# A change to a kernel

A Trainium2 kernel in raw Bass. Each change is traced through the code before it is run; then its result is given, and at the end why.

## The inputs

From the reference program:

~~~python
D_MODEL = 1024
BATCH = 1
SEQ = 256
DEPTH = 2
DEC_BATCH = 8
DEC_SEQ = 8
PAST_LEN = 1024
PAGE_SIZE = 128
N_EVEN = (DEPTH + 1) // 2
N_ODD = DEPTH // 2
HEAD_DIM = 64
BLK = 128
RMS_EPS = 1e-6
NEG = -1e30
A_Q_HEADS = D_MODEL // 128
A_KV_HEADS = A_Q_HEADS // 4
A_GQA = A_Q_HEADS // A_KV_HEADS
A_WINDOW = 128
A_Q_W = A_Q_HEADS * HEAD_DIM
A_KV_W = A_KV_HEADS * HEAD_DIM
B_WIDTH = D_MODEL // 2
B_GROUP_CH = 16
B_GROUPS = B_WIDTH // B_GROUP_CH
B_STATE = 64
C_WIDTH = D_MODEL // 2
C_BLOCKS = 8
C_BLOCK_W = C_WIDTH // C_BLOCKS
C_CONV = 4
C_POWER = 8.0
D_PAIRS = ((128, 1), (512, 4), (2048, 16))
D_N_GROUPS = 3
D_HEADS_PER = 4
D_QKV_W = D_N_GROUPS * D_HEADS_PER * HEAD_DIM
D_OUT_W = D_HEADS_PER * HEAD_DIM
T5_BUCKETS = 32
T5_MAX_DIST = 2048
T5_HEADS = A_Q_HEADS + D_N_GROUPS * D_HEADS_PER
MOE_GROUPS = 4
MOE_PER_GROUP = 4
MOE_EXPERTS = MOE_GROUPS * MOE_PER_GROUP
MOE_TOPK = 2
MOE_FF = 256
EVEN_IN = A_Q_W + 2 * A_KV_W + B_WIDTH
EVEN_OUT = A_Q_W + B_WIDTH
~~~

The reference program's inputs, by name, type and shape:

~~~text
x_prompt: float32 [1, 256, 1024]
x_sample: float32 [8, 8, 1024]
cache_a_kv: float32 [1, 8, 128, 2, 2, 64]
state_b: float32 [1, 8, 32, 64, 2]
state_c_h: float32 [1, 8, 512]
state_c_conv: float32 [1, 8, 3, 512]
cache_d_g0: float32 [1, 8, 128, 2, 4, 64]
cache_d_g1: float32 [1, 8, 512, 2, 4, 64]
cache_d_g2: float32 [1, 8, 1024, 2, 4, 64]
rel_table: float32 [32, 20]
norm_mix: float32 [2, 1024]
norm_ffn: float32 [2, 1024]
norm_final: float32 [1024]
w_in_even: float32 [1, 1024, 1280]
w_out_even: float32 [1, 1024, 1024]
sinks_a: float32 [1, 8]
s5_a_re: float32 [1, 32, 64]
s5_a_im: float32 [1, 32, 64]
s5_log_dt: float32 [1, 32]
s5_b_re: float32 [1, 32, 64, 16]
s5_b_im: float32 [1, 32, 64, 16]
s5_c_re: float32 [1, 32, 16, 64]
s5_c_im: float32 [1, 32, 16, 64]
s5_d: float32 [1, 512]
s5_glu_w: float32 [1, 512, 512]
s5_glu_b: float32 [1, 512]
w_in_odd: float32 [1, 1024, 3328]
w_out_odd: float32 [1, 768, 1024]
conv_w: float32 [1, 4, 512]
conv_b: float32 [1, 512]
gate_a_w: float32 [1, 8, 64, 64]
gate_a_b: float32 [1, 512]
gate_x_w: float32 [1, 8, 64, 64]
gate_x_b: float32 [1, 512]
lru_lambda: float32 [1, 512]
moe_router_g: float32 [2, 1024, 4]
moe_router_g_b: float32 [2, 4]
moe_router_e: float32 [2, 1024, 16]
moe_router_e_b: float32 [2, 16]
moe_w_gate: float32 [2, 16, 1024, 256]
moe_w_up: float32 [2, 16, 1024, 256]
moe_w_down: float32 [2, 16, 256, 1024]
~~~

## The kernel

This version passes the check below. Parts that the changes do not touch are left out, as marked.

~~~python
import math
from contextlib import ExitStack
import numpy as np
import concourse.bass as bass
from concourse import mybir
F32 = mybir.dt.float32
I32 = mybir.dt.int32
U32 = mybir.dt.uint32
BF16 = mybir.dt.bfloat16
ALU = mybir.AluOpType
ACT = mybir.ActivationFunctionType
AX = mybir.AxisListType
P = 128
D = 1024
KC = D // P
SEQ, NB, NS = 256, 8, 8
TOK = SEQ + NB * NS
ROWS = (P, P, NB * NS)
# ... lines 19 to 22 left out
G, GC, NST, CH = 32, 16, 64, 8
NCH = TOK // CH
PCH = SEQ // CH
PAIRS = G // 2
NBUCK = 32
A_H, D_H = 8, 4
WIN = ((128, 1), (512, 4), (2048, 16))
CACHE = (128, 512, 1024)
# ... lines 31 to 37 stand in the diff
    if n < exact:
        return n
    v = np.log(np.float32(n) / np.float32(exact)).astype(np.float32) / np.float32(math.log(2048 / exact)) * np.float32(exact)
    return min(exact + int(np.float32(v)), NBUCK - 1)
def bias_of(table, heads, dist, far, dil):
    ok = (0 <= dist) & (dist <= far) & (dist % dil == 0)
# ... lines 44 to 46 left out
class Carve:
    def __init__(self, tensor, size, at=0):
        self.tensor, self.size, self.at = tensor, size, at
    def take(self, *shape):
        n = int(np.prod(shape))
        assert self.at + n <= self.size, (self.at, n, self.size)
        ap = self.tensor[:, self.at:self.at + n]
        self.at += n
        names = "abcdef"[:len(shape)]
        if len(shape) > 1:
            ap = ap.rearrange("p (" + " ".join(names) + ") -> p " + " ".join(names),
                              **{c: s for c, s in zip(names[1:], shape[1:])})
        return ap
class Link:
    def __init__(self, eng, sem):
        self.eng, self.sem, self.n = eng, sem, 0
    def __call__(self, ins):
        self.n += 1
        ins.then_inc(self.sem, 1)
        self.eng.wait_ge(self.sem, self.n)
class Core:
    def __init__(self, nc, ctx):
        self.nc, self.ctx = nc, ctx
        sb = lambda name, shape, dt=F32: ctx.enter_context(nc.sbuf_tensor(name, shape, dt))
        self.ring = sb("ring", [P, RING * SLOT])
        self.resid = sb("resid", [P, 3, D])
        self.xnT = sb("xnT", [P, KC, TOK])
        self.ident = sb("ident", [P, P])
        self.small = sb("small", [P, 40 + 4 * KC])
        self.cols = self.small[:, 0:40]
        self.gains = self.small[:, 40:].rearrange("p (l k) -> p l k", l=4)
        self.stat = sb("stat", [P, 16])
        self.AR = 28900
# ... lines 80 to 97 stand in the diff
    def keep_sem(self, name):
        return self.nc.alloc_semaphore(name)
    def recycle(self):
# ... lines 101 to 110 left out
    def keep_clock_up(self, bank, n):
        for _ in range(n):
            self.nc.tensor.matmul(bank[:, :], self.ident[:, :], self.resid[:, 0, 0:512], start=True, stop=True)
    def slot(self, i, n=SLOT):
        at = self.items[i][0]
        if at < RING:
            return self.ring[:, at * SLOT:at * SLOT + n]
        end = self.AR - (SLOTS - 1 - at) * SLOT
# ... lines 119 to 135 stand in the diff
    sq_ok, ms_ok, rstd_ok = c.sem(name + "_sq"), c.sem(name + "_ms"), c.sem(name + "_rstd")
    xn_ok, pe_t, own, turned = c.sem(name + "_xn"), c.sem(name + "_pe_t"), c.sem(name + "_own"), c.sem(name + "_turned")
    @block.scalar
    def _(act):
        for t, rows in enumerate(ROWS):
            nc.scalar.activation(xn[0:rows, t], c.resid[0:rows, t], ACT.Square,
# ... lines 142 to 145 left out
    def _(dve):
        v, link = nc.vector, Link(dve, own)
# ... lines 148 to 151 left out
        for t, rows in enumerate(ROWS):
            v.tensor_scalar(xn[0:rows, t], c.resid[0:rows, t], c.stat[0:rows, 6 + t:7 + t], None,
                            ALU.mult).then_inc(xn_ok, 1)
        for t, rows in enumerate(ROWS):
# ... lines 156 to 162 left out
    def _(pe):
        for t, rows in enumerate(ROWS):
# ... lines 165 to 182 left out
def even_arena(c):
    t = {}
    ar = Carve(c.arena, c.AR)
    t["qT"], t["qS"], t["kT"], t["v"] = ar.take(4, SEQ), ar.take(NB, 32), ar.take(TOK), ar.take(3, P)
    t["uT"] = ar.take(4, TOK)
    late = ar.take(640)
# ... lines 189 to 205 left out
    at = ar.at
# ... lines 207 to 209 left out
    ar = Carve(c.arena, t_end(at), at)
# ... lines 211 to 227 left out
    zero = Carve(c.ring, SLOT, 4 * D)
# ... lines 229 to 232 left out
def copy_cache(eng, dst, src, w, row, copies):
# ... lines 234 to 237 left out
    eng.dma_start(dst[:, n * row:(w - NS) * row], old[:, (NS + n) * row:w * row]).then_inc(copies, 16)
def copy_d_cache(eng, x, n, copies):
    copy_cache(eng, x[f"o_d{n}_old"], x[f"cache_d_g{n}"], CACHE[n], 2 * D_H * HD, copies)
def even_mixer_block(c, x, ev, copies, zeroed):
# ... lines 242 to 264 left out
    yT, ygT, xn, bbar, bbd, oS, vs = (ev[n] for n in ("yT", "ygT", "xn", "bbar", "bbd", "oS", "vs"))
# ... lines 266 to 268 left out
    late = ev["late"]
# ... lines 270 to 276 left out
    bank = lambda name: c.bank[BANK_JOBS.index(name) % 8]
# ... lines 278 to 281 left out
    def filled(eng, name):
        eng.wait_ge(full, BANK_JOBS.index(name) + 1)
    def emptied(eng, name):
        if name in ACT_JOBS:
            eng.wait_ge(a_empty, ACT_JOBS.index(name) + 1)
        else:
            eng.wait_ge(d_empty, DVE_JOBS.index(name) + 1)
    group = lambda j, par: 2 * j + par
    with nc.Block(no_gpsimd_drain=True) as block:
        @block.sync
        def _(sp):
            sp.dma_start(ev["in"], x["even_in"]).then_inc(ld_in, 16)
            for t, src in enumerate((x["x_prompt"][0, 0:P, :], x["x_prompt"][0, P:SEQ, :],
                                     x["x_sample"].rearrange("b s d -> (b s) d"))):
                sp.dma_start(c.resid[0:ROWS[t], t, :], src).then_inc(ld_x[t], 16)
# ... lines 297 to 299 left out
            sp.dma_start(late, x["even_late"]).then_inc(ld_late, 16)
# ... lines 301 to 305 left out
            for s in range(CH):
                sp.dma_start(U[GC * (CH - 1 - s):GC * (CH - s)],
                             bass.AP(tensor=x["u_rows"].tensor, offset=s * NCH,
                                     ap=[[TOK, GC], [GC * TOK, G], [1, NCH]])).then_inc(u_in, 16)
# ... lines 310 to 329 left out
        def _(pool):
# ... lines 331 to 359 left out
            for n in range(3):
                src, dst = ((pa, pb), (sm[20], sm[21]), (sm[22], sm[23]))[n], ((sm[20], sm[21]), (sm[22], sm[23]),
# ... lines 362 to 380 left out
            pool.dma_start(x["y_rows"].rearrange("(a q) d -> a (q d)", q=2),
                           bass.AP(tensor=x["zeros"].tensor, offset=0, ap=[[0, PAIR_ROWS // 2], [1, 2 * D]])).then_inc(zeroed, 16)
# ... lines 383 to 386 left out
        def _(pe):
# ... lines 388 to 503 left out
            pe.wait_ge(p_ok["S"], 1)
# ... lines 505 to 564 left out
        def _(act):
# ... lines 566 to 574 left out
            def square(t):
                act.wait_ge(ld_x[t], 16)
                nc.scalar.activation(xn[0:ROWS[t], t], c.resid[0:ROWS[t], t], ACT.Square,
                                     accum_out=c.stat[0:ROWS[t], t:t + 1]).then_inc(sq_ok, 1)
# ... lines 579 to 597 left out
            def queries(i):
# ... lines 599 to 601 left out
                nc.scalar.copy(qT[:, i, :], bank(f"q{i}")[:, 0:SEQ]).then_inc(a_empty, 1)
# ... lines 603 to 632 left out
            exps("S", 4, lambda n: SS[:, n // 2, n % 2, :])
# ... lines 634 to 656 left out
        def _(dve):
# ... lines 658 to 689 left out
            def gain(t):
# ... lines 691 to 737 left out
            tmp = big[:, 0:PAIRS * P].rearrange("p (j s c) -> p j s c", s=CH, c=GC)
# ... lines 739 to 743 left out
            v.tensor_tensor(wt[:, 1], wt[:, 1], tmp, ALU.add).then_inc(wt_ok, 1)
            dve.wait_ge(wt_ok, 2)
            shape = [P, PAIRS, CH + 1, GC]
            pk = [pw[:, r].unsqueeze(3).broadcast_to(shape) for r in range(2)]
            cc = [ct[:, r].unsqueeze(2).broadcast_to(shape) for r in range(2)]
            cpv = [cp[:, r].rearrange("p j (k c) -> p j k c", c=GC) for r in range(2)]
            tmp = big.rearrange("p (j k c) -> p j k c", k=CH + 1, c=GC)
            v.tensor_tensor(cpv[0], pk[0], cc[0], ALU.mult)
            link(v.tensor_tensor(tmp, pk[1], cc[1], ALU.mult))
            v.tensor_tensor(cpv[0], cpv[0], tmp, ALU.subtract).then_inc(cp_ok, 1)
# ... lines 754 to 756 left out
            v.scalar_tensor_tensor(cpv[1], cpv[1], -1.0, tmp, ALU.mult, ALU.subtract).then_inc(cp_ok, 1)
# ... lines 758 to 777 left out
            flat = lambda ap: ap.rearrange("p r j n -> p (r j n)")
# ... lines 779 to 844 left out
    c.recycle()
PAIR_ROWS = 2 * TOK
# ... lines 847 to 853 stand in the diff
    k[:, P:2 * P] = np.arange(P)[:, None] < np.arange(P)[None, :]
    k[:, 2 * P:3 * P] = 1.0
# ... lines 856 to 896 stand in the diff
    sq_ok, ms_ok, rstd_ok, xn_ok, rows_out = s("sq"), s("ms"), s("rstd"), s("xn"), s("rows_out")
    own, earg, eok, tri_ok = s("own"), s("exp_arg"), s("exp"), s("tri")
    sel_ok, pos_pe, S0_ok, S_ok, idx_pe, idx_ok = s("sel"), s("pe_pos"), s("onehot0"), s("onehot"), s("pe_idx"), s("idx")
    first_pe, xt_pe, xt_ok = s("pe_x_first"), s("pe_xT"), s("xT")
    up_pe, sg_ok, hid_ok, ht_pe, ht_ok = s("pe_up"), s("silu"), s("hidden"), s("pe_hT"), s("hT")
# ... lines 902 to 915 stand in the diff
    n_parts = len(parts)
    where = {}
    for item, k0, n in items:
        w = c.slot(item)[:, 0:n * D].rearrange("p (k n) -> p k n", k=n)
        for q in range(n):
            where[k0 + q] = w[:, q, :]
    def gathered(eng, j):
        i = (j - 1) % XG
        eng.wait_ge(c.xg_in[i], 16 * (layer * loads[i] + (j - 1) // XG + 1))
    def scattered(eng, i, n):
        eng.wait_ge(c.y_out[i], y_base[i] + 16 * n)
# ... lines 927 to 933 stand in the diff
                sp.wait_ge(xn_ok, t + 1)
                sp.dma_start(x["x_rows"][t * P:t * P + rows, :], xn[0:rows, t]).then_inc(rows_out, 16)
                if t == 0:
                    sp.wait_ge(done, 6)
# ... lines 938 to 961 stand in the diff
                pool.wait_ge(yo_a, j + 1)
                pool.wait_ge(yo_b, j + 1)
# ... lines 964 to 981 stand in the diff
            def project(t, h):
                for q in range(n_parts):
# ... lines 984 to 986 left out
            def project_samples(first, end):
                for q in range(first, end):
# ... lines 989 to 1007 left out
            def gather_first(h):
                for q in range(4 * h, 4 * h + 4):
                    for t, rows in enumerate(ROWS):
                        last = nc.tensor.matmul(c.bank[h][:, (q % 4) * P:(q % 4 + 1) * P], xn[0:rows, t, q * P:(q + 1) * P],
                                                m["Sf"][0:rows, t].rearrange("p e s -> p (e s)"), start=(t == 0), stop=(t == 2))
                last.then_inc(first_pe, 1)
            def turn(j):
# ... lines 1015 to 1021 stand in the diff
                w = [c.slot(item0 + 2 * j + i)[:, 0:KC * 2 * FF].rearrange("p (k n) -> p k n", k=KC) for i in range(2)]
                c.arrived(pe, item0 + 2 * j)
                c.arrived(pe, item0 + 2 * j + 1)
                pe.wait_ge(xt_ok, 2 * j + 2)
                for q in range(KC):
# ... lines 1027 to 1030 left out
                last.then_inc(up_pe, 1)
            def turn_hidden(j):
                pe.wait_ge(hid_ok, j + 1)
                if j >= 1:
                    pe.wait_ge(ht_ok, j)
                for f in range(2):
                    last = nc.tensor.transpose(c.bank[6][:, f * P:(f + 1) * P], hid[:, j % 2, f * P:(f + 1) * P], c.ident[:, :])
# ... lines 1038 to 1043 stand in the diff
                    pe.wait_ge(yo_b, j)
                else:
                    pe.wait_ge(idx_ok, 1)
                for h in range(2):
                    for f in range(2):
                        for i in range(2):
                            half = slice(64 * i, 64 * i + 64)
                            last = nc.tensor.matmul(c.bank[4 + h][half, :], hidT[:, j % 2, f, half],
                                                    w[i][:, f, h * 512:(h + 1) * 512], start=(f == 0), stop=(f == 1))
                last.then_inc(dn_pe, 1)
            def turn_gates():
                pe.wait_ge(gate_ok, 3)
                for t, rows in enumerate(ROWS):
# ... lines 1057 to 1078 stand in the diff
            for item, _, _ in items:
                c.arrived(pe, item)
            project(0, 0)
# ... lines 1082 to 1085 left out
            pe.wait_ge(ld, ROUTER_LOADS)
# ... lines 1087 to 1107 left out
            for j in range(PAIR_N):
                for t in range(3):
                    last = nc.tensor.matmul(c.bank[5][:, 8 * j:8 * j + 8],
                                            m["S"][:, t, 2 * j:2 * j + 2, :].rearrange("p e s -> p (e s)"),
# ... lines 1112 to 1115 left out
            for j in range(PAIR_N):
                up(j)
# ... lines 1118 to 1129 stand in the diff
                                     accum_out=c.stat[0:rows, t:t + 1]).then_inc(sq_ok, 1)
                act.wait_ge(ms_ok, t + 1)
                nc.scalar.activation(c.stat[:, 6 + t:7 + t], c.stat[:, 3 + t:4 + t], ACT.Sqrt).then_inc(rstd_ok, 1)
                act.wait_ge(rstd_ok, t + 1)
                nc.scalar.activation(xn[0:rows, t], c.resid[0:rows, t], ACT.Copy, scale=c.stat[0:rows, 6 + t:7 + t]).then_inc(xn_ok, 1)
            act.wait_ge(earg, 1)
            nc.scalar.activation(m["ge"], m["ge"], ACT.Exp).then_inc(eok, 1)
            act.wait_ge(earg, 2)
            nc.scalar.activation(m["q"], m["q"], ACT.Exp).then_inc(eok, 1)
            for j in range(PAIR_N):
                act.wait_ge(up_pe, j + 1)
                if j >= 2:
                    act.wait_ge(hid_ok, j - 1)
                nc.scalar.activation(sg[:, j % 2], c.bank[2 + j % 2][:, 0:FF], ACT.Silu).then_inc(sg_ok, 1)
# ... lines 1144 to 1150 stand in the diff
                    act.wait_ge(gate_pe, 1)
                    nc.scalar.copy(m["G"], c.bank[7][:, 0:TOK]).then_inc(gate_sb, 1)
        @block.vector
        def _(dve):
# ... lines 1155 to 1173 left out
            def first_turned(h):
                dve.wait_ge(first_pe, h + 1)
                v.tensor_tensor(xgT[:, 0, 4 * h:4 * h + 4, :], c.bank[h][:, :].rearrange("p (k r) -> p k r", k=4),
                                c.gains[:, gain, 4 * h:4 * h + 4].unsqueeze(2).broadcast_to([P, 4, P]), ALU.mult).then_inc(xt_ok, 1)
            def xg_turned(j):
                dve.wait_ge(xt_pe, j)
                if j >= 2:
                    dve.wait_ge(up_pe, j - 1)
# ... lines 1182 to 1191 left out
            dve.wait_ge(ld, ROUTER_LOADS)
# ... lines 1193 to 1206 left out
                ins = v.scalar_tensor_tensor(m["lg"][0:rows, t], c.bank[6][0:rows, 32 * t:32 * t + 20], c.stat[0:rows, 6 + t:7 + t],
                                             m["rb"][0:rows], ALU.mult, ALU.add)
            link(ins)
            link(v.tensor_copy(m["g8"][:, :, 0:4], m["lg"][:, :, 0:4]))
# ... lines 1211 to 1216 left out
            v.tensor_tensor(m["ge"], m["lg"][:, :, 0:4], m["gmax"][:, :, 0:1].broadcast_to([P, 3, 4]), ALU.subtract)\
                .then_inc(earg, 1)
            link(v.tensor_copy(m["gidx"], m["gi"].bitcast(U32)[:, :, 0]))
            link(v.tensor_tensor(m["oh"], iota[:, 0:4].unsqueeze(1).broadcast_to([P, 3, 4]),
                                 m["gidx"].unsqueeze(2).broadcast_to([P, 3, 4]), ALU.is_equal))
            link(v.tensor_tensor(m["pick"], m["lg"][:, :, 4:20].rearrange("p t (g e) -> p t e g", g=4),
                                 m["oh"].unsqueeze(2).broadcast_to([P, 3, 4, 4]), ALU.mult))
            link(v.tensor_reduce(m["e8"][:, :, 0:4], m["pick"], AX.X, ALU.add))
# ... lines 1225 to 1231 left out
                ins = v.tensor_copy(m["eid"][:, q], m["ei"].bitcast(U32)[:, :, q])
            link(ins)
            for q in range(2):
                ins = v.scalar_tensor_tensor(m["eid"][:, q], m["gidx"], 4.0, m["eid"][:, q], ALU.mult, ALU.add)
            link(ins)
            for q in range(2):
                ins = v.tensor_tensor(m["sel"][:, q], iota[:, 0:E_N].unsqueeze(1).broadcast_to([P, 3, E_N]),
                                      m["eid"][:, q].unsqueeze(2).broadcast_to([P, 3, E_N]), ALU.is_equal)
            link(ins)
            link(v.memset(m["sel"][64:P, :, 2, :], 0.0))
            v.tensor_tensor(m["sum"], m["sel"][:, 0], m["sel"][:, 1], ALU.add).then_inc(sel_ok, 1)
            v.tensor_tensor(m["q"], m["emax"][:, :, 1], m["emax"][:, :, 0], ALU.subtract).then_inc(earg, 1)
            v.tensor_copy(m["R"][:, :, :, 2], m["sel"][:, 1])
            dve.wait_ge(pos_pe, 1)
            link(v.tensor_copy(m["pos"], c.bank[7][:, 0:48].rearrange("p (t e) -> p t e", t=3)))
            link(v.scalar_tensor_tensor(m["tmp"], m["pos"], 1.0, m["sum"], ALU.add, ALU.mult))
            link(v.tensor_scalar(m["tmp"], m["tmp"], -1.0, None, ALU.add))
            v.tensor_tensor(m["Sf"], iota[:, 0:CAP].unsqueeze(1).unsqueeze(1).broadcast_to([P, 3, 2, CAP]),
                            m["tmp"][:, :, 0:2].unsqueeze(3).broadcast_to([P, 3, 2, CAP]), ALU.is_equal).then_inc(S0_ok, 1)
            for t in range(3):
                v.tensor_tensor(m["S"][:, t], iota[:, 0:CAP].unsqueeze(1).broadcast_to([P, E_N, CAP]),
                                m["tmp"][:, t].unsqueeze(2).broadcast_to([P, E_N, CAP]), ALU.is_equal).then_inc(S_ok, 1)
# ... lines 1254 to 1258 left out
                ins = v.tensor_copy(m["pq"][half], c.bank[5][half, 0:8 * PAIR_N].rearrange("p (j i q) -> p i q j", i=2, q=4)[:, i])
            link(ins)
            off, pq = m["off"], m["pq"]
# ... lines 1262 to 1266 left out
            v.tensor_copy(m["idx"].bitcast(U32), off).then_inc(idx_ok, 1)
            first_turned(1)
            dve.wait_ge(eok, 2)
            link(v.tensor_reduce(m["gs"], m["ge"], AX.X, ALU.add))
# ... lines 1271 to 1276 left out
                link(v.tensor_tensor(m["tmp"], m["sel"][:, q], m["pos"], ALU.mult))
                link(v.tensor_reduce(m["pk"][:, q], m["tmp"], AX.X, ALU.add))
            link(v.tensor_scalar(m["ok"], m["pk"], float(CAP), None, ALU.is_lt))
            link(v.tensor_tensor(m["ok"], m["ok"], m["w"], ALU.mult))
            def pair_start(j):
# ... lines 1282 to 1284 left out
                v.tensor_tensor(hid[:, j % 2], sg[:, j % 2], c.bank[2 + j % 2][:, FF:2 * FF], ALU.mult).then_inc(hid_ok, 1)
                if j + 1 < PAIR_N:
# ... lines 1287 to 1293 stand in the diff
                g7 = [m["g7"], m["g7b"]]
                for q in range(2):
                    ins = v.tensor_tensor(g7[q], m["sel"][:, q, :, E_N - 2:E_N], m["ok"][:, q].unsqueeze(2).broadcast_to([P, 3, 2]), ALU.mult)
                link(ins)
                link(v.tensor_tensor(g7[0], g7[0], g7[1], ALU.add))
                dve.wait_ge(first_pe, 2)
                for t in range(3):
                    v.tensor_tensor(m["Sf"][:, t], m["S"][:, t, E_N - 2:E_N, :], g7[0][:, t].unsqueeze(2).broadcast_to([P, 2, CAP]),
                                    ALU.mult).then_inc(gate_ok, 1)
            def rest():
                link(v.tensor_tensor(m["pk"], m["w"], m["ok"], ALU.subtract))
                link(v.tensor_tensor(m["gov"], m["sel"][:, 0], m["pk"][:, 0].unsqueeze(2).broadcast_to([P, 3, E_N]), ALU.mult))
                link(v.tensor_tensor(m["tmp"], m["sel"][:, 1], m["pk"][:, 1].unsqueeze(2).broadcast_to([P, 3, E_N]), ALU.mult))
                link(v.tensor_tensor(m["gov"], m["gov"], m["tmp"], ALU.add))
                link(v.tensor_tensor(m["gov"], m["gov"], c.stat[:, 6:9].unsqueeze(2).broadcast_to([P, 3, E_N]), ALU.mult))
                link(v.tensor_reduce(m["gs"][:, 0:1], c.bank[7][:, 64:80], AX.X, ALU.max))
                link(v.tensor_scalar(m["gs"][:, 0:1], m["gs"][:, 0:1], float(CAP), 0.0, ALU.subtract, ALU.max))
                link(v.tensor_copy(m["cnt"].bitcast(I32), m["gs"][:, 0:1]))
            def earlier_only():
                link(v.tensor_scalar(m["pk"], m["eid"], float(E_N - 2), None, ALU.is_lt))
                link(v.tensor_tensor(m["ok"], m["ok"], m["pk"], ALU.mult))
# ... lines 1315 to 1338 stand in the diff
                    v.tensor_tensor(r, c.bank[banks[h]][:, :], r, ALU.add)
    c.recycle()
    return m
def overflow_block(c, x, layer, m):
    nc = c.nc
    n = f"v{layer}_"
    w_in, up_pe, sg_ok, hid_ok = c.sem(n + "w"), c.sem(n + "pe_up"), c.sem(n + "silu"), c.sem(n + "hid")
# ... lines 1346 to 1351 left out
    with nc.Block(no_gpsimd_drain=True) as block:
        @block.sync
        def _(sp):
            with sp.If(overflow(sp) > 0):
                with sp.Fori(0, E_N) as e:
                    sp.wait_ge(added, 3 * e + 1)
                    sp.dma_start(wov, x["w_moe"][layer, bass.ds(e, 1)].rearrange("o p n -> (o p) n")).then_inc(w_in, 16)
        @block.tensor
        def _(pe):
            with pe.If(overflow(pe) > 0):
                with pe.Fori(0, E_N) as e:
                    pe.wait_ge(w_in, 16 * e + 16)
                    for t, rows in enumerate(ROWS):
# ... lines 1365 to 1368 left out
                        last.then_inc(up_pe, 1)
                        pe.wait_ge(hid2, 3 * e + t + 1)
                        for q in range(2):
                            last = nc.tensor.transpose(c.bank[4][:, q * P:(q + 1) * P], m["hid"][:, 0, q * P:(q + 1) * P], c.ident[:, :])
# ... lines 1373 to 1376 left out
                                last = nc.tensor.matmul(c.bank[5 + h][0:rows, :], m["hidT"][:, 0, q, 0:rows],
                                                        dn[:, q, h * 512:(h + 1) * 512], start=(q == 0), stop=(q == 1))
                        last.then_inc(dn_pe, 1)
        @block.scalar
        def _(act):
            with act.If(overflow(act) > 0):
                with act.Fori(0, E_N) as e:
                    for t, rows in enumerate(ROWS):
                        act.wait_ge(up_pe, 3 * e + t + 1)
# ... lines 1386 to 1388 left out
                        nc.scalar.copy(m["hidT"][:, 0].rearrange("p k m -> p (k m)"), c.bank[4][:, 0:2 * P]).then_inc(ht_ok, 1)
        @block.vector
        def _(dve):
            with dve.If(overflow(dve) > 0):
                v = nc.vector
                v.tensor_copy(m["zero"][:, 0:1], m["gov"][:, 0, 0:1]).then_inc(added, 1)
                with dve.Fori(0, E_N) as e:
                    for t, rows in enumerate(ROWS):
                        dve.wait_ge(sg_ok, 3 * e + t + 1)
                        v.tensor_tensor(m["hid"][0:rows, 0], m["sg"][0:rows, 0], c.bank[2][0:rows, FF:2 * FF], ALU.mult)\
                            .then_inc(hid_ok, 1)
                        dve.wait_ge(hid_ok, 3 * e + t + 1)
                        v.tensor_tensor(m["hid"][0:rows, 0], m["hid"][0:rows, 0],
                                        m["gov"][0:rows, t, bass.ds(e, 1)].broadcast_to([rows, FF]), ALU.mult).then_inc(hid2, 1)
# ... lines 1403 to 1428 left out
def odd_arena(c):
    ar = Carve(c.arena, c.AR - 2 * SLOT)
# ... lines 1431 to 1448 left out
    at = ar.at
    t["xp"], t["xs"] = ar.take(4, SEQ + 3), ar.take(4, NB, NS + 3)
    t["PT0"] = c.arena[:, at:at + NCHUNK * P].rearrange("p (n k) -> p n k", n=NCHUNK)
    t["state"], t["sp"], t["h0T"], t["st"] = ar.take(4, 32), ar.take(6, 4), ar.take(4, NB), ar.take(4, 36)
    t["st_s"], t["st_p0"], t["st_p1"] = ar.take(2, 3), ar.take(3, 4), ar.take(3, 4)
    at = c.AR - 2 * SLOT
    t["B"] = [c.arena[:, at:at + STREAM[1]], c.arena[:, at + STREAM[1]:at + 2 * STREAM[1]]]
# ... lines 1456 to 1462 stand in the diff
    nc = c.nc
    full, a_empty, d_empty = c.sem("o_bank_full"), c.sem("o_act_emptied"), c.sem("o_dve_emptied")
    ld, bs_in, bias_in, b_in = c.sem("o_small"), c.sem("o_bs_in"), c.sem("o_bias_in"), [c.sem(f"o_stream_in{i}") for i in range(2)]
# ... lines 1466 to 1474 left out
    xn, xc, xp, xs, r, a, ig, st = (od[n] for n in ("xn", "xc", "xp", "xs", "r", "a", "ig", "st"))
    ga, gx = (od["gates"][:, 512 * i:512 * i + 512].rearrange("p (i m) -> p i m", i=4) for i in range(2))
    S, PT, PTn, rows_o = [od["S0"], od["S1"]], [od["PT0"], od["PT1"]], od["PTn"], od["rows_o"]
# ... lines 1478 to 1487 left out
    bank = lambda name: c.bank[ODD_BANK_JOBS.index(name) % 8]
# ... lines 1489 to 1492 left out
    def filled(eng, name):
        eng.wait_ge(full, ODD_BANK_JOBS.index(name) + 1)
    def emptied(eng, name):
        if name in ODD_ACT_JOBS:
            eng.wait_ge(a_empty, ODD_ACT_JOBS.index(name) + 1)
        else:
            eng.wait_ge(d_empty, ODD_DVE_JOBS.index(name) + 1)
    def stream_in(eng, n):
        eng.wait_ge(b_in[n % 2], 16 * (n // 2 + 1))
    with nc.Block(no_gpsimd_drain=True) as block:
        @block.sync
        def _(sp):
            def stream(n):
                sp.dma_start(B[n % 2][:, 0:STREAM[n % 2]], x[("stream_a", "stream_b")[n % 2]][n // 2]).then_inc(b_in[n % 2], 16)
# ... lines 1507 to 1515 stand in the diff
            sp.dma_start(od["bias"].rearrange("p g k -> p (g k)"), x["bias_d"]).then_inc(bias_in, 16)
            sp.dma_start(x["o_c"], st.rearrange("p i n -> p (i n)")).then_inc(out, 16)
            for n, name in enumerate(("s0a", "s0c", "s1a", "s1c")):
                filled(sp, name)
                stream(2 + n)
# ... lines 1521 to 1525 left out
            sp.dma_start(x["o_d_v"][0:SEQ].rearrange("(t p) n -> p t n", p=P), vt[:, 0:2]).then_inc(out, 16)
            sp.dma_start(x["o_d_v"][SEQ:TOK], vt[0:64, 2]).then_inc(out, 16)
# ... lines 1528 to 1539 left out
        def _(pool):
# ... lines 1541 to 1545 left out
        def _(pe):
# ... lines 1547 to 1646 left out
            def sample_out(half):
# ... lines 1648 to 1654 left out
                for n in range(NCHUNK):
                    if n % 4 == 0 and n < 8:
                        stream_in(pe, 4 + 2 * half + n // 4)
                    for b in range(4):
                        src = v_big[n // 4][:, b, n % 4, :] if n < 8 else v_small[:, b, :]
# ... lines 1660 to 1683 left out
            pe.wait_ge(ld, 32)
# ... lines 1685 to 1734 left out
        def _(act):
            def square(t):
                nc.scalar.activation(xn[0:ROWS[t], t], c.resid[0:ROWS[t], t], ACT.Square,
                                     accum_out=c.stat[0:ROWS[t], t:t + 1]).then_inc(sq_ok, 1)
# ... lines 1739 to 1763 left out
            def exp_sample(half):
                act.wait_ge(arg_s, half + 1)
                nc.scalar.activation(S[half], S[half], ACT.Exp, bias=st_s[:, half, 1:2], accum_out=st_s[:, half, 2:3]).then_inc(ex_s, 1)
# ... lines 1767 to 1780 left out
            def prompt_probs(t):
                flat = prompt_t[t].rearrange("p h n k -> p (h n k)")
                for n in range((3, 6)[t]):
                    filled(act, f"w{t}{n}")
                    nc.scalar.copy(flat[:, 512 * n:512 * n + 512], bank(f"w{t}{n}")[:, :]).then_inc(a_empty, 1)
# ... lines 1786 to 1801 left out
            for i in range(4):
                filled(act, f"xr{i}")
                nc.scalar.copy(xp[:, i, 3:SEQ + 3], bank(f"xr{i}")[:, 0:SEQ])
                nc.scalar.copy(xs[:, i, :, 3:], bank(f"xr{i}")[:, SEQ:TOK].rearrange("p (b s) -> p b s", b=NB)).then_inc(a_empty, 1)
# ... lines 1806 to 1842 left out
        def _(dve):
# ... lines 1844 to 1852 left out
            def gain(t):
# ... lines 1854 to 1875 left out
            dve.wait_ge(ld, 32)
# ... lines 1877 to 2004 left out
def final_block(c, x, copies, n_copies):
# ... lines 2006 to 2008 left out
    ld, sq_ok, ms_ok, rs_ok = c.sem("f_gain"), c.sem("f_sq"), c.sem("f_ms"), c.sem("f_rstd")
    y_ok, out, own = c.sem("f_y"), c.sem("f_out"), c.sem("f_own")
    with nc.Block(no_gpsimd_drain=True) as block:
        @block.sync
        def _(sp):
            sp.dma_start(g, bass.AP(tensor=x["norm_final"].tensor, offset=0, ap=[[0, P], [1, D]])).then_inc(ld, 16)
            for t, dst in enumerate((x["y_p"][0, 0:P], x["y_p"][0, P:SEQ], x["y_s"].rearrange("b s d -> (b s) d"))):
                sp.wait_ge(y_ok, t + 1)
                sp.dma_start(dst, y[0:ROWS[t], t]).then_inc(out, 16)
# ... lines 2018 to 2020 left out
        def _(act):
            for t, rows in enumerate(ROWS):
                nc.scalar.activation(y[0:rows, t], c.resid[0:rows, t], ACT.Square, accum_out=c.stat[0:rows, t:t + 1]).then_inc(sq_ok, 1)
# ... lines 2024 to 2026 left out
        def _(dve):
# ... lines 2028 to 2032 left out
            dve.wait_ge(ld, 16)
# ... lines 2034 to 2036 left out
def program(nc, x):
    with ExitStack() as ctx:
# ... lines 2039 to 2041 left out
        x["x_rows"] = nc.dram_tensor("x_rows", (TOK, D), F32, kind="Internal").ap()
# ... lines 2043 to 2063 left out
def packed(a):
# ... lines 2065 to 2078 left out
    flat = lambda v: v.reshape(P, -1)
# ... lines 2080 to 2168 left out
~~~

## The check

Each version is built for the chip and then run in the instruction-level simulator with its race detector on. The run must end, and the outputs must be finite and agree with the reference within bounds. A version can fail by a data race, a semaphore race, a deadlock, NaN or inf, wrong values, a read of memory that it has not written, or a refusal by the build. The simulator fills memory that was never written with NaN and refuses most reads of bytes that still belong to an earlier tile.

## Change 1, to the kernel above

~~~diff
--- before.py
+++ after.py
@@ -31,7 +31,7 @@
 E_N, FF, CAP = 16, 256, 64
 PAIR_N = E_N // 2
 SLOT = 6144
-RING, SLOTS = 3, 5
+RING, SLOTS = 3, 6
 def bucket(dist):
     n = max(dist, 0)
     exact = NBUCK // 2
@@ -80,18 +80,33 @@
         self.arena = sb("arena", [P, self.AR])
         self.bank = [ctx.enter_context(nc.psum_tensor(f"bank{i}", [P, 512], F32)) for i in range(8)]
         self.ring_in = [nc.alloc_semaphore(f"ring_in{i}") for i in range(SLOTS)]
-        self.xg_in = [nc.alloc_semaphore(f"xg_in{i}") for i in range(6)]
+        self.ring_dn = [nc.alloc_semaphore(f"ring_dn{i}") for i in range(SLOTS)]
+        self.xg_in = [nc.alloc_semaphore(f"xg_in{i}") for i in range(3)]
         self.y_out = [nc.alloc_semaphore(f"y_out{i}") for i in range(2)]
         self.items, self.need, self.temp, self.cleared = None, None, [], []
     def set_items(self, items):
-        self.items, self.need = items, []
-        landed = [0] * SLOTS
-        for at, _, _ in items:
+        self.items, self.need, self.need_dn = items, [], []
+        landed, down = [0] * SLOTS, [0] * SLOTS
+        for i, (at, _, _) in enumerate(items):
             landed[at] += 16
+            down[at] += 16 * is_expert(i)
             self.need.append(landed[at])
+            self.need_dn.append(down[at])
+    def load_up(self, sp, i):
+        at, _, src = self.items[i]
+        n = KC * 2 * FF
+        sp.dma_start(self.slot(i, n), src[:, 0:n]).then_inc(self.ring_in[at], 16)
+    def load_down(self, sp, i):
+        at, _, src = self.items[i]
+        n = KC * 2 * FF
+        sp.dma_start(self.slot(i)[:, n:SLOT], src[:, n:SLOT]).then_inc(self.ring_dn[at], 16)
     def load_item(self, sp, i):
         at, n, src = self.items[i]
-        sp.dma_start(self.slot(i, n), src).then_inc(self.ring_in[at], 16)
+        if is_expert(i):
+            self.load_up(sp, i)
+            self.load_down(sp, i)
+        else:
+            sp.dma_start(self.slot(i, n), src).then_inc(self.ring_in[at], 16)
     def sem(self, name):
         self.temp.append(self.nc.alloc_semaphore(name))
         return self.temp[-1]
@@ -119,17 +134,21 @@
         return self.arena[:, end - SLOT:end - SLOT + n]
     def arrived(self, eng, i):
         eng.wait_ge(self.ring_in[self.items[i][0]], self.need[i])
-MOE_SLOTS = ((4, 3, 2, 0, 1), (0, 1, 3, 4, 2))
+    def arrived_down(self, eng, i):
+        eng.wait_ge(self.ring_dn[self.items[i][0]], self.need_dn[i])
+MOE_SLOTS = ((5, 4, 2, 3, 0, 1), (2, 1, 4, 5, 3, 0))
 def ring_items(x):
     items = [(0, KC * 768, x["w_qkv"]), (1, KC * 512, x["w_u"]), (2, 4 * 512, x["w_glu"]),
              (0, 4 * D, x["w_out_even"][0]), (1, 4 * D, x["w_out_even"][1])]
-    items += [(MOE_SLOTS[0][e % 5], SLOT, x["w_moe"][0, e]) for e in range(E_N)]
-    items += [(3, KC * 512, x["w_xr"]), (1, KC * 512, x["w_gate_c"]), (2, KC * 768, x["w_q"]), (0, KC * 768, x["w_k"]),
-              (2, KC * 768, x["w_v"]), (2, 6 * D, x["w_out_odd"])]
-    items += [(MOE_SLOTS[1][e % 5], SLOT, x["w_moe"][1, e]) for e in range(E_N)]
+    items += [(MOE_SLOTS[0][e % 6], SLOT, x["w_moe"][0, e]) for e in range(E_N)]
+    items += [(1, KC * 512, x["w_xr"]), (1, KC * 512, x["w_gate_c"]), (0, KC * 768, x["w_q"]), (2, KC * 768, x["w_k"]),
+              (0, KC * 768, x["w_v"]), (0, 6 * D, x["w_out_odd"])]
+    items += [(MOE_SLOTS[1][e % 6], SLOT, x["w_moe"][1, e]) for e in range(E_N)]
     return items
 IT_QKV, IT_U, IT_GLU, IT_OUT_E, IT_MOE0 = 0, 1, 2, 3, 5
 IT_XR, IT_GATE, IT_Q, IT_K, IT_V, IT_OUT_O, IT_MOE1 = (IT_MOE0 + E_N + i for i in range(7))
+def is_expert(i):
+    return IT_MOE0 <= i < IT_MOE0 + E_N or IT_MOE1 <= i < IT_MOE1 + E_N
 COL_D, COL_GLU_B, COL_CONV_W, COL_CONV_B, COL_GA_B, COL_GX_B, COL_LAM = 0, 4, 8, 24, 28, 32, 36
 def norm_steps(c, block, name, gain, xn):
     nc = c.nc
@@ -847,7 +866,7 @@
 SKIP = 1.0e6
 ROUTER_LOADS = 16
 LAST = PAIR_N - 1
-XG = 6
+XG = 3
 def route_consts():
     k = np.zeros((P, 3 * P + 4), np.float32)
     k[:, 0:P] = np.arange(P)[None, :]
@@ -856,41 +875,44 @@
     for t in range(3):
         k[:, 3 * P + t] = t * P + np.arange(P)
     return k
-def moe_arena(c):
-    ar = Carve(c.arena, c.AR - 2 * SLOT)
-    t = {"xn": ar.take(3, D), "route_in": ar.take(3 * P + 4 + KC * 20 + 20)}
+def moe_arena(c, layer):
+    ar = Carve(c.arena, c.AR - 3 * SLOT)
+    t = {"xn": ar.take(3, D)}
+    at = ar.at
+    t["route_in"] = ar.take(3 * P + 4 + KC * 20 + 20)
     k = t["route_in"][:, 0:3 * P + 4]
     t["k"], t["rb"] = k, t["route_in"][:, 3 * P + 4 + KC * 20:3 * P + 4 + KC * 20 + 20]
     t["wr"] = t["route_in"][:, 3 * P + 4:3 * P + 4 + KC * 20].rearrange("p (k n) -> p k n", n=20)
+    late = Carve(c.arena, at + 3 * P + 4 + KC * 20 + 20, at)
+    t["G"], t["diag"] = late.take(TOK), late.take(2, 64)
     ar.at = 3904
-    t["S"] = ar.take(3 * E_N * CAP // 2).bitcast(BF16).rearrange("p (t e s) -> p t e s", t=3, e=E_N)
-    t["Sf"] = ar.take(3, 2, CAP)
+    yo = ar.take(2 * D)
+    t["yo"] = yo.rearrange("p (i d) -> p i d", i=2)
+    t["S"] = yo[:, 0:3 * E_N * CAP // 2].bitcast(BF16).rearrange("p (t e s) -> p t e s", t=3, e=E_N)
+    t["sg"] = ar.take(2, FF)
+    ar.at = 6464
     at = ar.at
-    t["G"] = ar.take(TOK)
-    t |= {"xgT": ar.take(2, KC, P), "sg": ar.take(2, FF), "hid": ar.take(2, FF), "hidT": ar.take(2, 2, P)}
-    at = ar.at
-    xg = ar.take(3, D)
-    t["xg"] = [xg[:, i] for i in range(3)] + [t["xn"][:, i] for i in range(3)]
-    flat = [t["xn"].rearrange("p t d -> p (t d)"), xg.rearrange("p t d -> p (t d)")]
-    t["own_xg"] = xg
-    t["yp"] = [[f[:, i * D:(i + 1) * D] for i in range(2)] for f in flat] + [[f[:, 2 * D:3 * D] for f in flat]]
-    t["yp2"] = [f[:, 0:2 * D] for f in flat]
-    t |= {"yo": ar.take(2, D), "lg": ar.take(3, 20), "R_room": ar.take(3 * E_N * 2), "idx": ar.take(2, PAIR_N),
-          "gmax": ar.take(3, 8), "g8": ar.take(3, 8), "gi": ar.take(3, 8), "e8": ar.take(3, 8),
-          "emax": ar.take(3, 8), "ei": ar.take(3, 8), "ge": ar.take(3, 4), "gs": ar.take(3), "gidx": ar.take(3),
-          "oh": ar.take(3, 4), "pick": ar.take(3, 4, 4), "q": ar.take(3), "r": ar.take(3), "w": ar.take(2, 3),
-          "eid": ar.take(2, 3), "sel": ar.take(2, 3, E_N), "sum_room": ar.take(3 * E_N // 2), "tri_room": ar.take(P), "pos": ar.take(3, E_N),
-          "tmp": ar.take(3, E_N), "pk": ar.take(2, 3), "ok": ar.take(2, 3), "gov": ar.take(3, E_N), "cnt": ar.take(1),
-          "zero": ar.take(E_N), "off": ar.take(2, PAIR_N), "pq": ar.take(4, PAIR_N), "g7": ar.take(3, 2), "g7b": ar.take(3, 2),
-          "diag": ar.take(2, 64)}
+    t["xgT"] = c.arena[:, at:at + 2 * D].rearrange("p (i k m) -> p i k m", i=2, k=KC)
+    ar.at += 2 * D
+    first = Carve(c.arena, at + 2 * D, at + D)
+    t |= {"lg": first.take(3, 20), "R_room": first.take(3 * E_N * 2), "gmax": first.take(3, 8), "g8": first.take(3, 8),
+          "gi": first.take(3, 8), "e8": first.take(3, 8), "emax": first.take(3, 8), "ei": first.take(3, 8), "gidx": first.take(3),
+          "oh": first.take(3, 4), "pick": first.take(3, 4, 4), "sum_room": first.take(3 * E_N // 2), "tri_room": first.take(P),
+          "off": first.take(2, PAIR_N), "pq": first.take(4, PAIR_N)}
+    t |= {"hid": ar.take(2, FF), "hidT": ar.take(2, 2, P), "Sf": ar.take(3, 2, CAP), "idx": ar.take(2, PAIR_N),
+          "ge": ar.take(3, 4), "gs": ar.take(3), "q": ar.take(3), "r": ar.take(3), "w": ar.take(2, 3),
+          "eid": ar.take(2, 3), "sel": ar.take(2, 3, E_N), "pos": ar.take(3, E_N), "tmp": ar.take(3, E_N), "pk": ar.take(2, 3),
+          "ok": ar.take(2, 3), "gov": ar.take(3, E_N), "cnt": ar.take(1), "zero": ar.take(E_N), "g7": ar.take(3, 2), "g7b": ar.take(3, 2)}
     t["sum"] = t["sum_room"].bitcast(BF16).rearrange("p (t e) -> p t e", t=3)
     t["tri"] = t["tri_room"].bitcast(BF16)
     t["R"] = t["R_room"].bitcast(BF16).rearrange("p (t e q) -> p t e q", t=3, e=E_N)
+    back = c.AR - (2, 3)[layer] * SLOT
+    t["yp"] = c.arena[:, back:back + 3 * 2 * D].rearrange("p (t m) -> p t m", t=3)
     t["wov"] = c.arena[:, c.AR - SLOT:c.AR]
     return t
 def moe_block(c, x, layer, name, parts, items, zeroed):
     nc = c.nc
-    m = moe_arena(c)
+    m = moe_arena(c, layer)
     s = lambda what: c.sem(f"m{layer}_{what}")
     ld = s("router_in")
     done, added, turned_pe, turned, lg_pe = s("pe_out"), s("added"), s("pe_t"), s("turned"), s("pe_logits")
@@ -902,14 +924,13 @@
     dn_pe, yo_a, yo_b = s("pe_down"), s("yo_lo"), s("yo_hi")
     yp_in, gate_ok, gate_pe, gate_sb, diag_ok, sum_pe = [s(f"rows_in{t}") for t in range(3)], s("gates"), s("pe_gates"), s("gates_sb"), s("diag"), s("pe_sum")
     xg_zero = s("xg_zero")
-    gain, xn, xg, xgT, yo, sg, hid, hidT = 2 + layer, m["xn"], m["xg"], m["xgT"], m["yo"], m["sg"], m["hid"], m["hidT"]
+    gain, xn, xgT, yo, sg, hid, hidT = 2 + layer, m["xn"], m["xgT"], m["yo"], m["sg"], m["hid"], m["hidT"]
     k = m["k"]
     iota, tri, ones = k[:, 0:P], m["tri"][:, 0:P], m["tri"][:, P:2 * P]
     gather_idx, scatter_idx = m["idx"].bitcast(U32)[:, 0], m["idx"].bitcast(U32)[:, 1]
-    item0, early, late = ((IT_MOE0, (2,), (3, 4)), (IT_MOE1, (), (4,)))[layer]
-    after = {j: [item0 + e for e in (2 * j + 5, 2 * j + 6) if e < E_N] for j in range(PAIR_N)}
-    if layer == 0:
-        after[5], after[6], after[7] = after[5] + [IT_XR], [IT_Q, IT_K], [IT_GATE]
+    item0, early, late = ((IT_MOE0, (2, 3), (4, 5)), (IT_MOE1, (4,), (5,)))[layer]
+    after = {j: [item0 + e for e in (2 * j + 6, 2 * j + 7) if e < E_N] for j in range(PAIR_N)}
+    odd_w = {5: [IT_XR, IT_Q], 7: [IT_K]} if layer == 0 else {}
     y_scatters = [len(range(i, LAST, 2)) for i in range(2)]
     y_base = [16 * layer * n for n in y_scatters]
     loads = [len([j for j in range(1, PAIR_N) if (j - 1) % XG == i]) for i in range(XG)]
@@ -927,7 +948,6 @@
     with nc.Block(no_gpsimd_drain=True) as block:
         @block.sync
         def _(sp):
-            sp.dma_start(m["route_in"], x["route_in"][layer]).then_inc(ld, 16)
             for e in early:
                 c.load_item(sp, item0 + e)
             for t, rows in enumerate(ROWS):
@@ -938,24 +958,25 @@
                     for e in late:
                         c.load_item(sp, item0 + e)
             for j in range(PAIR_N):
+                for item in after[j]:
+                    sp.wait_ge(up_pe, j + 1)
+                    c.load_up(sp, item)
                 sp.wait_ge(dn_pe, j + 1)
+                for item in after[j]:
+                    c.load_down(sp, item)
                 if j == LAST - 1:
                     for i in range(2):
                         scattered(sp, i, y_scatters[i])
                     rows = x["y_rows"].rearrange("(t two) d -> t (two d)", two=2)
-                    for t in range(2):
-                        sp.dma_start(m["yp2"][t], rows[t * P:(t + 1) * P, :]).then_inc(yp_in[t], 16)
-                    for q in range(2):
-                        sp.dma_start(m["yp"][2][q][0:64], rows[SEQ:TOK, q * D:(q + 1) * D]).then_inc(yp_in[2], 16)
-                for item in after[j]:
+                    for t in range(3):
+                        sp.dma_start(m["yp"][0:ROWS[t], t], rows[t * P:t * P + ROWS[t], :]).then_inc(yp_in[t], 16)
+                for item in odd_w.get(j, []):
                     c.load_item(sp, item)
         @block.gpsimd
         def _(pool):
-            nc.gpsimd.memset(m["own_xg"], 0.0).then_inc(xg_zero, 1)
-            pool.wait_ge(xg_zero, 1)
             nc.gpsimd.memset(xn[64:P, 2], 0.0).then_inc(xg_zero, 1)
             def gather(j):
-                pool.indirect_dma_start(out=xg[(j - 1) % XG], out_offset=None, in_=x["x_rows"],
+                pool.indirect_dma_start(out=xn[:, (j - 1) % XG], out_offset=None, in_=x["x_rows"],
                                         in_offset=bass.IndirectOffsetOnAxis(ap=gather_idx[:, j:j + 1], axis=0),
                                         bounds_check=TOK - 1, oob_is_err=False).then_inc(c.xg_in[(j - 1) % XG], 16)
             def scatter(j):
@@ -964,18 +985,17 @@
                 pool.indirect_dma_start(out=x["y_rows"], out_offset=bass.IndirectOffsetOnAxis(ap=scatter_idx[:, j:j + 1], axis=0),
                                         in_=yo[:, j % 2], in_offset=None, bounds_check=PAIR_ROWS - 1,
                                         oob_is_err=False).then_inc(c.y_out[j % 2], 16)
-            pool.wait_ge(xg_zero, 2)
+            pool.wait_ge(xg_zero, 1)
             pool.wait_ge(rows_out, 48)
             pool.wait_ge(idx_ok, 1)
-            for j in range(1, 4):
+            pool.wait_ge(first_pe, 2)
+            for j in range(1, 1 + XG):
                 gather(j)
-            pool.wait_ge(first_pe, 2)
-            for j in range(4, 1 + XG):
-                gather(j)
-            pool.wait_ge(xt_pe, 1)
-            gather(LAST)
             pool.wait_ge(zeroed, 16)
             for j in range(LAST):
+                if 1 + XG + j < PAIR_N:
+                    pool.wait_ge(xt_pe, j + 1)
+                    gather(1 + XG + j)
                 scatter(j)
         @block.tensor
         def _(pe):
@@ -1015,7 +1035,7 @@
                 gathered(pe, j)
                 pe.wait_ge(xt_ok, 2 * j)
                 for q in range(KC):
-                    last = nc.tensor.transpose(c.bank[q // 4][:, (q % 4) * P:(q % 4 + 1) * P], xg[(j - 1) % XG][:, q * P:(q + 1) * P],
+                    last = nc.tensor.transpose(c.bank[q // 4][:, (q % 4) * P:(q % 4 + 1) * P], xn[:, (j - 1) % XG, q * P:(q + 1) * P],
                                                c.ident[:, :])
                 last.then_inc(xt_pe, 1)
             def up(j):
@@ -1038,6 +1058,8 @@
                 last.then_inc(ht_pe, 1)
             def down(j):
                 w = [c.slot(item0 + 2 * j + i)[:, KC * 2 * FF:SLOT].rearrange("p (k n) -> p k n", k=2) for i in range(2)]
+                c.arrived_down(pe, item0 + 2 * j)
+                c.arrived_down(pe, item0 + 2 * j + 1)
                 pe.wait_ge(ht_ok, j + 1)
                 if j >= 1:
                     pe.wait_ge(yo_a, j)
@@ -1057,22 +1079,24 @@
                     last = nc.tensor.transpose(c.bank[7][:, t * P:t * P + rows], m["Sf"][0:rows, t].rearrange("p e s -> p (e s)"),
                                                c.ident[0:rows, 0:rows])
                 last.then_inc(gate_pe, 1)
+            def sum_samples():
+                pe.wait_ge(gate_sb, 1)
+                pe.wait_ge(yp_in[2], 16)
+                pe.wait_ge(diag_ok, 1)
+                pe.wait_ge(hid_ok, PAIR_N)
+                for q in range(2):
+                    for h in range(2):
+                        nc.tensor.matmul(c.bank[0][64 * h:64 * h + 64, :], m["diag"][0:64, q, :],
+                                         m["yp"][0:64, 2, q * D + h * 512:q * D + (h + 1) * 512], start=(q == 0), stop=False)
             def sum_last():
                 y7 = yo[:, LAST % 2]
-                pe.wait_ge(gate_sb, 1)
-                pe.wait_ge(yp_in[2], 32)
-                pe.wait_ge(diag_ok, 1)
-                for q in range(2):
-                    for h in range(2):
-                        nc.tensor.matmul(c.bank[3][64 * h:64 * h + 64, :], m["diag"][0:64, q, :],
-                                         m["yp"][2][q][0:64, h * 512:(h + 1) * 512], start=(q == 0), stop=False)
                 pe.wait_ge(yo_a, PAIR_N)
                 pe.wait_ge(yo_b, PAIR_N)
                 for h in range(2):
-                    last = nc.tensor.matmul(c.bank[3][64 * h:64 * h + 64, :], m["G"][:, SEQ:TOK], y7[:, h * 512:(h + 1) * 512],
+                    last = nc.tensor.matmul(c.bank[0][64 * h:64 * h + 64, :], m["G"][:, SEQ:TOK], y7[:, h * 512:(h + 1) * 512],
                                             start=False, stop=True)
                 last.then_inc(sum_pe, 1)
-                for t, banks in enumerate(((0, 1), (2, 7))):
+                for t, banks in enumerate(((1, 2), (3, 7))):
                     for h in range(2):
                         nc.tensor.matmul(c.bank[banks[h]][:, :], m["G"][:, t * P:(t + 1) * P], y7[:, h * 512:(h + 1) * 512],
                                          start=True, stop=True).then_inc(sum_pe, 1)
@@ -1118,12 +1142,15 @@
                 if j + 1 < PAIR_N:
                     turn(j + 1)
                 turn_hidden(j)
+                if j == LAST:
+                    sum_samples()
                 down(j)
                 if j == 1:
                     turn_gates()
             sum_last()
         @block.scalar
         def _(act):
+            act.dma_start(m["route_in"], x["route_in"][layer]).then_inc(ld, 16)
             for t, rows in enumerate(ROWS):
                 act.wait_ge(added, 2 * t + 2)
                 nc.scalar.activation(xn[0:rows, t], c.resid[0:rows, t], ACT.Square,
@@ -1144,7 +1171,9 @@
                 act.wait_ge(ht_pe, j + 1)
                 nc.scalar.copy(hidT[:, j % 2].rearrange("p f m -> p (f m)"), c.bank[6][:, 0:2 * P]).then_inc(ht_ok, 1)
                 act.wait_ge(dn_pe, j + 1)
-                if j >= 2:
+                if j < 2:
+                    act.wait_ge(gate_ok, 3)
+                else:
                     scattered(act, j % 2, j // 2)
                 nc.scalar.copy(yo[:, j % 2, 0:512], c.bank[4][:, :]).then_inc(yo_a, 1)
                 if j == 2:
@@ -1287,7 +1316,9 @@
                     xg_turned(j + 1)
             def pair_end(j):
                 dve.wait_ge(dn_pe, j + 1)
-                if j >= 2:
+                if j < 2:
+                    dve.wait_ge(gate_ok, 3)
+                else:
                     scattered(dve, j % 2, j // 2)
                 v.tensor_copy(yo[:, j % 2, 512:D], c.bank[5][:, :]).then_inc(yo_b, 1)
             def last_gates():
@@ -1315,24 +1346,27 @@
                 for q in range(2):
                     ins = v.tensor_tensor(m["diag"][0:64, q], c.ident[0:64, 0:64], m["ok"][0:64, q, 2:3].broadcast_to([64, 64]), ALU.mult)
                 ins.then_inc(diag_ok, 1)
+            def earlier_rows(t):
+                dve.wait_ge(yp_in[t], 16)
+                r = c.resid[:, t]
+                for q in range(2):
+                    link(v.scalar_tensor_tensor(r, m["yp"][:, t, q * D:(q + 1) * D], m["ok"][:, q, t:t + 1], r, ALU.mult, ALU.add))
             for j in range(PAIR_N):
                 pair_start(j)
                 if j == 0:
+                    last_gates()
                     rest()
-                    last_gates()
                 if j == 1:
                     earlier_only()
+                if j == LAST:
+                    earlier_rows(0)
                 pair_end(j)
-            for t in range(2):
-                dve.wait_ge(yp_in[t], 16)
-                r = c.resid[:, t]
-                for q in range(2):
-                    link(v.scalar_tensor_tensor(r, m["yp"][t][q], m["ok"][:, q, t:t + 1], r, ALU.mult, ALU.add))
+            earlier_rows(1)
             dve.wait_ge(sum_pe, 1)
             for h in range(2):
                 r = c.resid[0:64, 2, h * 512:(h + 1) * 512]
-                v.tensor_tensor(r, c.bank[3][64 * h:64 * h + 64, :], r, ALU.add)
-            for t, banks in enumerate(((0, 1), (2, 7))):
+                v.tensor_tensor(r, c.bank[0][64 * h:64 * h + 64, :], r, ALU.add)
+            for t, banks in enumerate(((1, 2), (3, 7))):
                 for h in range(2):
                     dve.wait_ge(sum_pe, 2 + 2 * t + h)
                     r = c.resid[:, t, h * 512:(h + 1) * 512]
@@ -1456,7 +1490,7 @@
     ar = Carve(c.arena, c.AR, at + 2 * STREAM[1])
     t["S0"], t["PTn"] = ar.take(NALL), ar.take(3, P)
     t["S1"] = c.ring[:, SLOT + KC * 512:SLOT + KC * 512 + NALL]
-    zero = Carve(c.ring, SLOT, 0)
+    zero = Carve(c.ring, 3 * SLOT, 2 * SLOT)
     t["s0"], t["s1"], t["pt0"] = zero.take(4, 3, P), zero.take(4, 3, 2 * P), zero.take(4, 3, P)
     return t
 def odd_mixer_block(c, x, od, copies):
@@ -1507,9 +1541,10 @@
             sp.dma_start(od["state"].rearrange("p i n -> p (i n)"), x["odd_state"]).then_inc(ld, 16)
             sp.dma_start(od["gates"], x["odd_gates"]).then_inc(ld, 16)
             sp.dma_start(bs, x["bs_d"]).then_inc(bs_in, 16)
+            stream(0)
             stream(1)
             filled(sp, "xr3")
-            stream(0)
+            c.load_item(sp, IT_GATE)
             filled(sp, "q5")
             c.load_item(sp, IT_V)
             sp.wait_ge(fin_ok, 1)
~~~

### Trace

1. Hunks in order.
- Header: `RING, SLOTS = 3, 6`.
- Core: a `ring_dn` set, three `xg_in`, `load_up`/`load_down` splitting an expert at column 4096.
- `MOE_SLOTS` and `ring_items` renumbered, `is_expert` added; `XG = 3`.
- `moe_arena`: size AR-3*SLOT, many overlays, `yp` in a ring slot.
- moe SP: loads by halves. Pool: gathers land in `xn`.
- PE: `arrived_down`, `sum_samples`, banks of the last sums permuted.
- ACT: loads `route_in`, waits `gate_ok`. DVE: `last_gates` before `rest`, `earlier_rows(0)` moved up.
- Odd block: `zero` in ring slot 2, `stream(0)` at once, `IT_GATE` loaded after xr3.

2. Addresses in fp32 columns. Slot 5 is 22756..28900, slot 4 is 16612..22756, slot 3 is 10468..16612. The moe carve limit is 28900-18432 = 10468. `xn` 0..3072, `route_in` 568 to 3640, `yo` 3904..5952, `sg` to 6464, `xgT` 6464..8512. `first` sums to 563 of 1024. Then hid 9024, hidT 9536, Sf 9920, idx 9936, and the small tensors 314 more: 10250. The carve fits with 218 to spare. The arena itself does not grow.

3. Slot recycling, layer 0 `(5,4,2,3,0,1)`. e0 and e1 occupy the bytes the old slots 4 and 3 had, so the even block's unprinted preloads go to the same memory. Early e2 and e3 use slots 2 and 3; late e4 and e5 use slots 0 and 1, which hold `w_out_even`, after `sp.wait_ge(done, 6)`. j=0 loads e6,e7 over e0,e1; j=4 loads e14,e15 over e8,e9 (slots 2,3); j=5 to 7 load none. XR (slot 1) and Q (slot 0) go out after dn_pe 6, the last use of e10,e11. K in slot 2 waits for dn_pe 8, the end of e14. Layer 1 `(2,1,4,5,3,0)`: early e4 in slot 3, late e5 in slot 0 over `w_out_odd`, again after done 6.

4. Can an up load overwrite weights in use? `sp.wait_ge(up_pe, j + 1)` precedes `load_up`, and the Trainium skill's tensor engine page says matmuls complete in program order, so all gate/up reads of pair j are over. Columns 4096..6144 are replaced only after dn_pe. The counts match: `need` rises 16 per item, `need_dn` 16 per expert, and the halves have separate semaphores with one load in flight each.

5. Does early slot 3 (10468..16612) hit live projection inputs? For layer 0 the printed even arena takes 3904 columns first; the place of `parts` is left out, here and in the odd arena. The previous code memset 9728..12800 at block start, so that stretch is not live; 12800..16612 is not shown. The new early writes in 7488..8512 (`tri`, `R`) carry the same uncertainty. The literals `ar.at = 3904` and 6464 differ by 2560, which is two 4x320 tensors, and everything placed between them is written only after the projections. No printed line contradicts safety.

6. `S` now shares `yo`. Readers of S are the index matmuls (ahead of idx_ok) and `last_gates`. ACT's first two copies wait `gate_ok` 3, and so does DVE's `pair_end`; later ones wait for scatters. `gate_ok` comes after the S reads, so no overlap.

7. `last_gates` ahead of `rest`: `rest` reads `bank[7][:, 64:80]`, and `turn_gates` writes bank 7 columns 0..320 after only `gate_ok` 3. Is the read now unordered? `turn_gates` runs after `down(1)`, which waits `yo_b` 1. That comes from `pair_end(0)`, issued on DVE after `rest`, whose bank read is linked. Ordered.

8. `first` lies in `xgT[:, 1]`. Its first overwrite is `xg_turned(1)`, inside `pair_start`. R and tri are read by PE before idx_ok; lg, gidx, off and pq are consumed by linked DVE steps before the pair loop. `eid`, `ok`, `w`, `sel`, `pos` and `tmp`, used later, stand outside. `G` and `diag` cover iota and the router weights: `diag` is written at j=1 and G after gate_pe, both past the last printed iota read.

9. Gathers into `xn`: readers of xn are the x_rows store (rows_out 48) and gather_first (first_pe 2), both waited. The memset of xn[64:P,2] is `xg_zero` 1. j=4 lands in xn[0] after xt_pe 1, j=5 after xt_pe 2, j=7 after xt_pe 4. `loads` is 3,2,2, and turn(7) waits 16*(3*layer+3). Rows skipped as out of bounds keep finite old rows.

10. Cycle on Pool? gather 5 follows scatter 0, which needs `yo` of pair 0; turn(5) is in iteration 4. gather 7 follows scatter 2; turn(7) is in iteration 6. No cycle.

11. `sum_samples` before down(7): yp_in[2] 16 needs dn_pe 7 and all scatters 0..6, which need pair_end(6), none dependent on pair 7. hid_ok 8 is issued in `pair_start(7)` before `earlier_rows(0)` blocks DVE. Bank 0 was last read by xg_turned(7), covered by up(7)'s `xt_ok` 16. Halves 0..63 and 64..127 are different quadrants, so each `start` clears only its own; no other start hits bank 0 before `sum_last`. Banks 1, 2, 3 and 7 are closed by xt_ok, hid_ok 8 and gate_sb.

12. `yp`: layer 0 in slot 4, whose last expert e13 is pair 6; layer 1 in slot 3, last e10. The loads follow dn_pe 7. Shapes are [rows, 2048] on both sides, and one DMA gives 16, matching the waits. `earlier_rows(0)` changes resid[:, 0]; the PE dummy matmuls that read resid do not appear in the printed pair loop.

13. Odd block: slots 0 and 2 swap roles (Q, V, OUT_O against K, zero, e0), consistent with `zero` at 2*SLOT. Stream 0 was held back because XR lay in B[0]; XR is now in ring slot 1, so the earlier issue is free. GATE overwrites XR after xr3 is filled. Its job order is left out, but previously GATE was the last of the weights requested in the MoE block (XR, Q, K, GATE), so a wait on it ahead of xr is unlikely. S1 starts after column 4096 of slot 1 and XR ends there.

14. Nothing found fails. The riskiest access is `rest` reading bank 7 after `gate_ok`, closed by `pe.wait_ge(yo_b, j)` in down(1); the residual doubt is where the odd block's parts lie against slot 3 and `first`. Forecast: the check is expected to pass.

Verdict before the run: it passes the check (chance of passing: 80 in 100).

### Result

The version passed the check. It also gave the right result on a Trainium2 chip.

## Why change 1 passed

A near version failed with a data race:

~~~text
RaceCondition: Single-core race (core 0)
READ(ring) without proper synchronization with prior op WRITE(ring) that updates ring_dn0 to 16, but this READ only waited on ring_dn0 >= 0. The prior op is SDMA packets on HWDGE queue of SP (qSPDynamicHW) engines 0,1,2,3,4,5,6,7,8,9,10,11,12,13,14,15 (#7 on engine 0).
Prior Instruction I-59 :  SP DMACopy out=[dt.float32@ring_set+4096:[[18432, 128], [1, 2048]]] in=[dt.float32@in_w_qkv_set+4096:[[6144, 128], [1, 2048]]] queue=qSPDynamicHW mode=Copy oob_is_err=True cce_op=AluOpType.bypass single_packet=False ant_dge_precooked=True  update:S[ring_dn0]+=16
[cut]
~~~

From that version to this one:

~~~diff
--- before.py
+++ after.py
@@ -88,7 +88,7 @@
         self.items, self.need, self.need_dn = items, [], []
         landed, down = [0] * SLOTS, [0] * SLOTS
-        for at, n, _ in items:
+        for i, (at, _, _) in enumerate(items):
             landed[at] += 16
-            down[at] += 16 * (n == SLOT)
+            down[at] += 16 * is_expert(i)
             self.need.append(landed[at])
             self.need_dn.append(down[at])
@@ -103,5 +103,5 @@
     def load_item(self, sp, i):
         at, n, src = self.items[i]
-        if n == SLOT:
+        if is_expert(i):
             self.load_up(sp, i)
             self.load_down(sp, i)
@@ -142,5 +142,5 @@
              (0, 4 * D, x["w_out_even"][0]), (1, 4 * D, x["w_out_even"][1])]
     items += [(MOE_SLOTS[0][e % 6], SLOT, x["w_moe"][0, e]) for e in range(E_N)]
-    items += [(1, KC * 512, x["w_xr"]), (1, KC * 512, x["w_gate_c"]), (0, KC * 768 - 0, x["w_q"]), (2, KC * 768, x["w_k"]),
+    items += [(1, KC * 512, x["w_xr"]), (1, KC * 512, x["w_gate_c"]), (0, KC * 768, x["w_q"]), (2, KC * 768, x["w_k"]),
               (0, KC * 768, x["w_v"]), (0, 6 * D, x["w_out_odd"])]
     items += [(MOE_SLOTS[1][e % 6], SLOT, x["w_moe"][1, e]) for e in range(E_N)]
@@ -148,4 +148,6 @@
 IT_QKV, IT_U, IT_GLU, IT_OUT_E, IT_MOE0 = 0, 1, 2, 3, 5
 IT_XR, IT_GATE, IT_Q, IT_K, IT_V, IT_OUT_O, IT_MOE1 = (IT_MOE0 + E_N + i for i in range(7))
+def is_expert(i):
+    return IT_MOE0 <= i < IT_MOE0 + E_N or IT_MOE1 <= i < IT_MOE1 + E_N
 COL_D, COL_GLU_B, COL_CONV_W, COL_CONV_B, COL_GA_B, COL_GX_B, COL_LAM = 0, 4, 8, 24, 28, 32, 36
 def norm_steps(c, block, name, gain, xn):
~~~

The place most easily broken is the split of a ring item into two DMAs on two semaphores. `arrived` waits only on `ring_in`; `arrived_down` appears in print only in `down(j)`, for experts. So an item may be split only if each of its readers is ordered after every half that it reads, here by a wait on that half's semaphore. `if is_expert(i):` keeps this right by deciding from the item's index, and `down[at] += 16 * is_expert(i)` counts alike.

The near version decided by size: `if n == SLOT:`. `SLOT` is 6144, and `KC * 768` = 8 × 768 = 6144 as well, so `w_qkv` matched, as would `w_q`, `w_k`, `w_v` and `w_out_odd` (`6 * D` = 6144). The message shows it: I-59 writes `ring_set+4096`, 2048 columns, from `in_w_qkv_set+4096`, and raises `ring_dn0` to 16, while a ring read "only waited on ring_dn0 >= 0". The reader is cut from the message; likely it is a PE projection matmul behind `arrived`.

The rule is in the Trainium skill's DMA page: of a DMA's completion count only the full value means that all its data has landed, and two DMAs through the same engine are not ordered; the message shows a read that had waited on none of `ring_dn0`'s count. The printed part of the message names `w_qkv` alone; whether the other four weights would fail the same way is not shown.

The trace in hindsight. Step 4 came nearest to deciding: it matched 16 per item on `need` against 16 per expert on `need_dn`. It did not ask whether a non-expert item of 6144 columns could be split, which is the fault the near version had, so the main risk was only partly closed. Steps 6, 7 and 11 soundly close the `S`/`yo`, bank 7 and bank 0 overlaps. Steps 3, 5 and 13 rested on left-out lines: the even block's preloads, where `parts` lies against slot 3 and `first`, and the bank job order before `IT_GATE`. The pass settles those three doubts for the checker's run, and the run on the chip gave the right result.

To carry over. When one load is split into two DMAs with separate semaphores, list every item that the splitting condition selects, with sizes worked out, and check that each of its readers is ordered after every half that it reads, as by a wait on that half's semaphore.
